# A change to a kernel

A Trainium2 kernel in Tile for eight cores. Each change is traced through the code before it is run; then its result is given, and at the end why.

## The inputs

From the reference program:

~~~python
D_MODEL = 1024
BATCH = 1
SEQ = 512
DEPTH = 2
N_META = 16
BLOCK = 128
WINDOW = 128
ATT_HEADS = 8
ATT_KV_HEADS = 2
HEAD_DIM = 64
SSM_HEADS = 16
SSM_HEAD_DIM = 64
SSM_INNER = SSM_HEADS * SSM_HEAD_DIM
SSM_GROUPS = 2
SSM_STATE = 64
SSM_CONV = 4
CONF_DIM = D_MODEL
CONF_KERNEL = 31
D_FF = 4 * D_MODEL
EPS = 1e-6
LN_EPS = 1e-5
Q_W = ATT_HEADS * HEAD_DIM
KV_W = ATT_KV_HEADS * HEAD_DIM
BC_W = SSM_GROUPS * SSM_STATE
XBC_W = SSM_INNER + 2 * BC_W
S_Q = Q_W
S_K = S_Q + KV_W
S_V = S_K + KV_W
S_Z = S_V + SSM_INNER
S_XBC = S_Z + XBC_W
IN_W = S_XBC + SSM_HEADS
MIX_W = Q_W + SSM_INNER
N_EVEN = (DEPTH + 1) // 2
N_ODD = DEPTH // 2
FRONT_PAD = BLOCK - N_META
kernel_name = "hybrid_swa_ssd_conformer_trunk"
~~~

The reference program's inputs, by name, type and shape, before any split over the cores:

~~~text
x: bfloat16 [1, 512, 1024]
meta_tokens: bfloat16 [16, 1024]
mix_norm_even: bfloat16 [1, 1024]
w_in: bfloat16 [1, 1024, 3088]
ssm_conv_w: bfloat16 [1, 4, 1280]
ssm_conv_b: bfloat16 [1, 1280]
dt_bias: bfloat16 [1, 16]
a_log: bfloat16 [1, 16]
d_skip: bfloat16 [1, 16]
ssm_norm_w: bfloat16 [1, 1024]
q_norm: bfloat16 [1, 64]
k_norm: bfloat16 [1, 64]
sinks: bfloat16 [1, 8]
w_out: bfloat16 [1, 1536, 1024]
mix_norm_odd: bfloat16 [1, 1024]
pw1_w: bfloat16 [1, 1024, 2048]
pw1_b: bfloat16 [1, 2048]
dw_w: bfloat16 [1, 31, 1024]
dw_b: bfloat16 [1, 1024]
ln_g: bfloat16 [1, 1024]
ln_b: bfloat16 [1, 1024]
pw2_w: bfloat16 [1, 1024, 1024]
pw2_b: bfloat16 [1, 1024]
mlp_norm: bfloat16 [2, 1024]
w_up: bfloat16 [2, 1024, 4096]
w_down: bfloat16 [2, 4096, 1024]
~~~

## The kernel

This version passes the check below.

~~~python
import numpy as np
import ml_dtypes
import concourse.bass as bass
from concourse import mybir
BF = mybir.dt.bfloat16
F32 = mybir.dt.float32
AF = mybir.ActivationFunctionType
OP = mybir.AluOpType
AX = mybir.AxisListType
EPS = 1e-6
LN_EPS = 1e-5
NEG = -1e30
ALL = ("core_a", "core_b", "hbm")
G8 = [list(range(8))]
def input_shard_spec():
    return {
        "dt_bias": (None, ALL),
        "a_log": (None, ALL),
        "d_skip": (None, ALL),
        "sinks": (None, ALL),
        "ssm_norm_w": (None, ALL),
        "w_out": (None, None, ALL),
        "mix_norm_odd": (None, ALL),
        "dw_w": (None, None, ALL),
        "dw_b": (None, ALL),
        "ln_g": (None, ALL),
        "ln_b": (None, ALL),
        "pw2_w": (None, None, ALL),
        "pw2_b": (None, ALL),
        "mlp_norm": (None, ALL),
        "w_up": (None, None, ALL),
        "w_down": (None, ALL, None),
    }
C_ID, C_TRI, C_ONE, C_BLK, C_SEL, C_DIST = 0, 128, 256, 384, 512, 768
D_M1, D_CUR, D_PREV, D_M2, D_M0 = 0, 17, 145, 273, 290
D_TC, D_TP, D_TM = 435, 563, 691
D_END = 963
C_END = C_DIST + D_END
BIG = 1e30
def _consts():
    c = np.zeros((128, C_END), np.float32)
    p = np.arange(128)[:, None]
    f = np.arange(128)[None, :]
    c[:, C_ID:C_ID + 128] = p == f
    c[:, C_TRI:C_TRI + 128] = p <= f
    c[:, C_ONE:C_ONE + 128] = 1.0
    c[:, C_BLK:C_BLK + 128] = np.where((p // 64) == (f // 64), 1.0 / 64, 0)
    c[0:4, C_SEL:C_SEL + 128] = 1.0
    c[4:8, C_SEL + 128:C_SEL + 256] = 1.0
    d = np.zeros((128, D_END), np.float32)
    j16 = np.arange(16)[None, :]
    cur = np.where(p >= f, p - f, BIG)
    prev = np.where(f > p, p + 128 - f, BIG)
    m0 = np.where(p >= j16, np.minimum(p - j16, 128), BIG)
    m1 = np.minimum(p + 16 - j16, 128)
    d[:, D_M1:D_M1 + 16] = m1
    d[:, D_CUR:D_CUR + 128] = cur
    d[:, D_PREV:D_PREV + 128] = prev
    d[:, D_M2:D_M2 + 16] = 128
    d[:, D_M0:D_M0 + 16] = m0
    d[:, D_TC - 128:D_TC] = cur.T
    d[:, D_TC:D_TC + 128] = cur.T
    d[:, D_TP:D_TP + 128] = prev.T
    d[0:16, D_TM:D_TM + 16] = m0[0:16].T
    d[0:16, D_TM + 16:D_TM + 144] = m1.T
    d[0:16, D_TM + 144:D_TM + 272] = 128
    c[:, C_DIST:C_END] = d
    return c.astype(ml_dtypes.bfloat16)
R_CWX, R_CWB, R_CBX, R_CBB, R_SN, R_QK, R_GO, R_GM = 0, 4, 8, 9, 10, 11, 12, 13
R_BA, R_BG, R_DWB, R_LNG, R_LNB, R_P2B, R_DW = 15, 16, 17, 18, 19, 20, 21
DBG = False
class Half:
    pass
def kernel(tc, ins, outs):
    nc = tc.nc
    out = outs[0]
    V, S, T, P, D = nc.vector, nc.scalar, nc.tensor, nc.gpsimd, nc.sync
    ctab = nc.inline_tensor(_consts(), name="ctab")
    ptab = nc.inline_tensor(
        np.stack([[-(2.0 ** -(h + 1)), 0.0] for h in range(8)]).astype(np.float32), name="ptab")
    pid_s = nc.sync.partition_id()
    pid_a = nc.scalar.partition_id()
    pid_p = nc.gpsimd.partition_id()
    def grp(pid):
        return pid // 4
    from contextlib import ExitStack
    with ExitStack() as es:
        W = es.enter_context(tc.sbuf_pool(name="wts", bufs=1))
        K = es.enter_context(tc.sbuf_pool(name="keep", bufs=1))
        X = es.enter_context(tc.sbuf_pool(name="tmp", bufs=2))
        RX = es.enter_context(tc.sbuf_pool(name="rx", bufs=3))
        PM = es.enter_context(tc.psum_pool(name="pm", bufs=3))
        PA = es.enter_context(tc.psum_pool(name="pa", bufs=2))
        PS = es.enter_context(tc.psum_pool(name="ps", bufs=2))
        PT = es.enter_context(tc.psum_pool(name="pt", bufs=1))
        def dbg(name, ap, shape, dt):
            if DBG:
                t = nc.dram_tensor("dbg_" + name, list(shape), dt)
                nc.sync.dma_start(out=t[tuple(slice(None) for _ in shape)], in_=ap)
        def after(later, earlier, sync=False):
            cls = mybir.DependencyClass.Sync if sync else mybir.DependencyClass.NoSync
            tc.add_manual_dep(later.ins, earlier.ins.name, mybir.DependencyInfo(cls, mybir.DependencyReason.DATA), reason="order")
        xt = K.tile([80, 1024], BF, name="xt")
        x2 = ins["x"][0]
        D.dma_start(out=xt[0:32, :], in_=x2[bass.ds(pid_s * 32, 32), :])
        D.dma_start(out=xt[32:64, :], in_=x2[bass.ds(pid_s * 32 + 256, 32), :])
        S.dma_start(out=xt[64:80, :], in_=ins["meta_tokens"][:, :])
        ct = W.tile([128, C_END], BF, name="ct")
        S.dma_start(out=ct[:, 0:128], in_=ctab[:, 0:128])
        gT = K.tile([128, 8], BF, name="gT")
        S.dma_start(out=gT[:], in_=ins["mix_norm_even"][0].rearrange("(k p) -> p k", p=128))
        ident, tri = ct[:, C_ID:C_ID + 128], ct[:, C_TRI:C_TRI + 128]
        ones, blk64 = ct[:, C_ONE:C_ONE + 128], ct[:, C_BLK:C_BLK + 128]
        ec = K.tile([128, 4], F32, name="ec")
        V.memset(ec[:, 0:2], EPS)
        V.memset(ec[:, 2:3], LN_EPS)
        V.memset(ec[:, 3:4], 43.0)
        c43 = ec[:, 3:4]
        S.add_instruction(mybir.InstLoadActFuncSet(act_func_set_id=6, name=nc.get_next_instruction_name(), engine=S.engine))
        def power(o, i, scale, p, bias=None):
            S.activation(o, i, AF.Ln, scale=scale, bias=ec[0:i.shape[0], 0:1] if bias is None else bias)
            return S.activation(o, o, AF.Exp, scale=p)
        win = W.tile([128, 8, 578], BF, name="win")
        wi = ins["w_in"][0].rearrange("(k p) c -> p k c", p=128)
        g_s = grp(pid_s)
        offs = [(0, 768 + pid_s * 128, 128), (128, 1792 + pid_s * 128, 128), (256, 2816 + g_s * 64, 64),
                (320, 2944 + g_s * 64, 64), (384, pid_s * 64, 64), (448, 512 + g_s * 64, 64),
                (512, 640 + g_s * 64, 64), (576, 3072 + pid_s * 2, 2)]
        def load_win(idx, gate=None):
            for o, src, w in [offs[i] for i in idx]:
                d = D.dma_start(out=win[:, :, o:o + w], in_=wi[:, :, bass.ds(src, w)])
                if gate is not None:
                    after(d, gate, sync=True)
        load_win((4, 5, 6, 7))
        junk = K.tile([80, 1024], BF, name="junk")
        ssx = K.tile([80, 4], F32, name="ssx")
        S.activation(junk[:, 0:560], xt[:, 0:560], AF.Square, accum_out=ssx[:, 0:1])
        V.scalar_tensor_tensor(junk[:, 560:], xt[:, 560:], 1.0, xt[:, 560:], OP.mult, OP.mult, accum_out=ssx[:, 1:2])
        V.tensor_scalar(ssx[:, 2:3], ssx[:, 1:2], 1.0 / 1024, EPS, OP.mult, OP.add)
        power(ssx[:, 3:4], ssx[:, 0:1], 1.0 / 1024, -0.5, bias=ssx[:, 2:3])
        dgx = K.tile([80, 2, 80], BF, name="dgx")
        V.tensor_scalar(dgx[:, 0, :], ident[0:80, 0:80], ssx[:, 3:4], None, OP.mult)
        V.scalar_tensor_tensor(dgx[:, 1, :], ident[0:80, 0:80], ssx[:, 3:4], dgx[:, 0, :], OP.mult, OP.subtract)
        up = [PM.tile([128, 4, 80], F32, name="up", tag="mm") for _ in range(2)]
        for k in range(8):
            for lo in range(2):
                T.matmul(up[k // 4][:, k % 4, :], lhsT=xt[:, k * 128:(k + 1) * 128], rhs=dgx[:, lo, :], start=lo == 0, stop=lo == 1)
        fl = [K.tile([128, 8, 32], BF, name=f"fl{i}") for i in range(2)]
        uT = [K.tile([128, 8, 272], BF, name="uTA", tag="partA"), K.tile([128, 8, 256], BF, name="uTB", tag="partB")]
        def gain_k(j, n):
            return gT[:, 4 * j:4 * j + 4].unsqueeze(2).to_broadcast([128, 4, n])
        for i in range(2):
            for j in range(2):
                v_up = V.tensor_tensor(fl[i][:, 4 * j:4 * j + 4, :], up[j][:, :, 32 * i:32 * i + 32], gain_k(j, 32), OP.mult)
        for j in range(2):
            V.tensor_tensor(uT[0][:, 4 * j:4 * j + 4, 0:16], up[j][:, :, 64:80], gain_k(j, 16), OP.mult)
        def ag(stream, dst, src, pattern="R p f -> S p R f", kind="repeat"):
            with tc.collective(replica_groups=G8, shared_outs=[dst], sems=1, stream=stream) as cc:
                (recv,) = cc.sems
                inc = cc.remote_dma_broadcast_einops(dst, src, remote_sem=recv, **{kind: pattern})
                cc.wait_inc(recv, inc, acquire=[dst])
        def rs(stream, dst, src):
            with tc.collective(replica_groups=G8, shared_outs=[dst], shared_ins=[src], sems=1, stream=stream) as cc:
                (recv,) = cc.sems
                inc = cc.remote_dma_broadcast_einops(dst, src, remote_sem=recv, reduce="R p S f -> S p f", op=OP.add)
                cc.wait_inc(recv, inc, acquire=[dst], acquire_for_writing=[src])
        H = []
        for i in range(2):
            h = Half()
            h.i = i
            h.s = "AB"[i]
            h.nt = (272, 256)[i]
            h.t0 = (0, 272)[i]
            h.blk = [[(0, 16), (16, 128), (144, 128)], [(0, 128), (128, 128)]][i]
            h.b0 = (0, 3)[i]
            H.append(h)
        dA = uT[0][:, :, 16:272].rearrange("p k (r j) -> p k r j", r=8)
        dB = uT[1][:, :, :].rearrange("p k (r j) -> p k r j", r=8)
        ag("A", dA, fl[0][:], "R p k j -> S p k R j")
        ag("B", dB, fl[1][:], "R p k j -> S p k R j")
        prm = K.tile([64, 128], BF, name="prm")
        g_a = grp(pid_a)
        cw = ins["ssm_conv_w"][0]
        cb = ins["ssm_conv_b"]
        sp = K.tile([128, 8], BF, name="sp")
        tb = K.tile([128, 2], F32, name="tb")
        g_p = grp(pid_p)
        P.dma_start(out=sp[:, 0:2], in_=ins["dt_bias"][0:1, :].to_broadcast([128, 2]))
        P.dma_start(out=sp[:, 2:4], in_=ins["a_log"][0:1, :].to_broadcast([128, 2]))
        S.dma_start(out=ct[:, 128:], in_=ctab[:, 128:])
        S.dma_start(out=prm[R_CWX:R_CWX + 4, :], in_=cw[:, bass.ds(pid_a * 128, 128)])
        S.dma_start(out=prm[R_CWB:R_CWB + 4, 0:64], in_=cw[:, bass.ds(g_a * 64 + 1024, 64)])
        S.dma_start(out=prm[R_CWB:R_CWB + 4, 64:128], in_=cw[:, bass.ds(g_a * 64 + 1152, 64)])
        small = [
            (prm[R_QK:R_QK + 1, 0:64], ins["q_norm"][:, :]),
            (prm[R_QK:R_QK + 1, 64:128], ins["k_norm"][:, :]),
            (prm[R_CBX:R_CBX + 1, :], cb[:, bass.ds(pid_p * 128, 128)]),
            (prm[R_CBB:R_CBB + 1, 0:64], cb[:, bass.ds(g_p * 64 + 1024, 64)]),
            (prm[R_CBB:R_CBB + 1, 64:128], cb[:, bass.ds(g_p * 64 + 1152, 64)]),
            (prm[R_SN:R_SN + 1, :], ins["ssm_norm_w"][:, :]),
            (prm[R_GO:R_GO + 1, :], ins["mix_norm_odd"][:, :]),
            (prm[R_GM:R_GM + 2, :], ins["mlp_norm"][:, :]),
            (sp[:, 4:5], ins["sinks"][0:1, :].to_broadcast([128, 1])),
            (tb[:], ptab[bass.ds(pid_p, 1), :].to_broadcast([128, 2])),
            (sp[0:64, 5:6], ins["d_skip"][0:1, 0:1].to_broadcast([64, 1])),
            (sp[64:128, 5:6], ins["d_skip"][0:1, 1:2].to_broadcast([64, 1])),
        ]
        load_win((2, 3, 1, 0), v_up)
        for o, src in small:
            P.dma_start(out=o, in_=src)
        xr = K.tile([128, 4, 128], BF, name="xr")
        xm = K.tile([16, 128], BF, name="xm")
        prm_late = [
            (R_BA, 1, ins["pw1_b"][:, bass.ds(pid_s * 128, 128)]),
            (R_BG, 1, ins["pw1_b"][:, bass.ds(pid_s * 128 + 1024, 128)]),
            (R_DWB, 1, ins["dw_b"][:, :]), (R_LNG, 1, ins["ln_g"][:, :]), (R_LNB, 1, ins["ln_b"][:, :]),
            (R_P2B, 1, ins["pw2_b"][:, :]),
        ]
        prm2 = K.tile([64, 128], BF, name="prm2")
        woa = W.tile([64, 8, 128], BF, name="woa")
        wos = W.tile([128, 8, 128], BF, name="wos")
        wup = [W.tile([128, 8, 512], BF, name=f"wup{i}") for i in range(2)]
        wdn = [W.tile([128, 4, 1024], BF, name=f"wdn{i}") for i in range(2)]
        wp1 = W.tile([128, 8, 256], BF, name="wp1")
        wp2 = W.tile([128, 8, 128], BF, name="wp2")
        p1 = ins["pw1_w"][0].rearrange("(k p) c -> p k c", p=128)
        def late_loads(gate):
            L = []
            L.append(D.dma_start(out=xr[:], in_=x2[:, bass.ds(pid_s * 128, 128)].rearrange("(b p) d -> p b d", p=128)))
            L.append(D.dma_start(out=xm[:], in_=ins["meta_tokens"][:, bass.ds(pid_s * 128, 128)]))
            L.append(D.dma_start(out=woa[:], in_=ins["w_out"][0, 0:512, :].rearrange("(r p) d -> p r d", p=64)))
            L.append(D.dma_start(out=wos[:], in_=ins["w_out"][0, 512:1536, :].rearrange("(r p) d -> p r d", p=128)))
            def load_mlp(i):
                for j in range(2):
                    L.append(D.dma_start(out=wup[i][:, 4 * j:4 * j + 4, :], in_=ins["w_up"][i, j * 512:j * 512 + 512, :].rearrange("(k p) f -> p k f", p=128)))
                for j in range(2):
                    L.append(D.dma_start(out=wdn[i][:, 2 * j:2 * j + 2, :], in_=ins["w_down"][i, j * 256:j * 256 + 256, :].rearrange("(m p) f -> p m f", p=128)))
            load_mlp(0)
            L.append(D.dma_start(out=prm2[R_DW - R_BA:R_DW - R_BA + 31, :], in_=ins["dw_w"][0]))
            for r, n, src in prm_late:
                L.append(D.dma_start(out=prm2[r - R_BA:r - R_BA + n, :], in_=src))
            L.append(D.dma_start(out=wp1[:, :, 0:128], in_=p1[:, :, bass.ds(pid_s * 128, 128)]))
            L.append(D.dma_start(out=wp1[:, :, 128:256], in_=p1[:, :, bass.ds(pid_s * 128 + 1024, 128)]))
            L.append(D.dma_start(out=wp2[:], in_=ins["pw2_w"][0].rearrange("(k p) d -> p k d", p=128)))
            load_mlp(1)
            for d in L:
                after(d, gate, sync=True)
        spf = K.tile([128, 8], F32, name="spf")
        after(V.tensor_copy(spf[:, 0:4], sp[:, 0:4]), v_up)
        na = K.tile([128, 2], F32, name="na")
        S.activation(na[:], spf[:, 2:4], AF.Exp)
        V.tensor_scalar(na[:], na[:], -1.0, None, OP.mult)
        pp = PT.tile([128, 64], BF, name="pp", tag="pt")
        T.transpose(pp[:, 0:15], prm[0:15, :], ident[0:15, 0:15])
        pc = K.tile([128, 24], F32, name="pc")
        after(V.tensor_copy(pc[:, 0:15], pp[:, 0:15]), v_up)
        def col(r):
            return pc[:, r:r + 1]
        V.tensor_scalar(pc[0:64, R_QK:R_QK + 1], pc[0:64, R_QK:R_QK + 1], 0.125, None, OP.mult)
        nb_ = K.tile([128, 2], F32, name="nb_")
        V.tensor_scalar(nb_[:], pc[:, R_CBX:R_CBX + 2], 43.0, None, OP.add)
        cdx = K.tile([128, 9, 128], BF, name="cdx")
        for i in (4, 5, 6, 7, 0, 1, 2, 3):
            V.tensor_scalar(cdx[:, i, :], ident, col(R_CWX + i), None, OP.mult)
        after(V.tensor_copy(spf[:, 4:6], sp[:, 4:6]), v_up)
        bias = K.tile([128, D_END], BF, name="bias")
        V.tensor_scalar(bias[:], ct[:, C_DIST:C_END], tb[:, 0:1], None, OP.mult)
        for o in (D_M1, D_M2, D_M0):
            V.tensor_copy(bias[:, o + 16:o + 17], sp[:, 4:5])
        sk = K.tile([32, 1], F32, name="sk")
        V.tensor_tensor(sk[:], spf[0:32, 4:5], ident[0:32, 16:17], OP.mult)
        V.tensor_scalar(bias[0:32, D_TM:D_TM + 272], bias[0:32, D_TM:D_TM + 272], sk[:], None, OP.add)
        V.tensor_scalar(cdx[:, 8, :], ident, spf[:, 5:6], None, OP.mult)
        xraw = K.tile([128, 3 + 528], BF, name="xraw")
        braw = K.tile([128, 3 + 528], BF, name="braw")
        V.memset(xraw[:, 0:3], 0.0)
        V.memset(braw[:, 0:3], 0.0)
        kT = K.tile([64, 528], BF, name="kT")
        kM = K.tile([64, 17], BF, name="kM")
        V.memset(kM[:, 16:17], 0.0)
        vt = K.tile([128, 5, 128], BF, name="vt")
        P.memset(vt[:, :, 64:128], 1.0)
        P.memset(vt[0:32, 0, 0:64], 0.0)
        st = K.tile([64, 128], F32, name="st")
        def residual():
            hp = PM.tile([128, 528], BF, name="hp", tag="mm")
            T.transpose(hp[:, 0:16], xm[:], ident[0:16, 0:16])
            for b in range(4):
                T.transpose(hp[:, 16 + b * 128:144 + b * 128], xr[:, b, :], ident)
            for h in H:
                h.h = K.tile([128, h.nt], F32, name=f"h0{h.s}")
                S.copy(h.h[:], hp[:, h.t0:h.t0 + h.nt])
        def sigmoid_of(z, bias43, scale, n, nm, on_act=True):
            e = X.tile([128, 272], F32, name="e" + nm, tag="th")[:, 0:n]
            S.activation(e, z, AF.Relu, bias=bias43, scale=scale)
            S.activation(e, e, AF.Exp, bias=c43, scale=-1.0)
            if on_act:
                S.activation(e, e, AF.Ln, bias=1.0)
                S.activation(e, e, AF.Exp, scale=-1.0)
            else:
                V.tensor_scalar(e, e, 1.0, None, OP.add)
                V.reciprocal(e, e)
            return e
        def silu_from(ps, outs_, n, bias43, fbias, nm):
            e = sigmoid_of(ps, bias43, 1.0, n, nm)
            for o, (p0, p1_) in outs_:
                if fbias is None:
                    V.tensor_tensor(o, ps[p0:p1_], e[p0:p1_], OP.mult)
                else:
                    V.scalar_tensor_tensor(o, ps[p0:p1_], fbias[p0:p1_], e[p0:p1_], OP.add, OP.mult)
        def stage_proj(h):
            nt, u, s = h.nt, uT[h.i], h.s
            nb = len(h.blk)
            def proj(o):
                ps = PM.tile([128, 272], F32, name="mm", tag="mm")
                for k in range(8):
                    T.matmul(ps[:, 0:nt], lhsT=win[:, k, o:o + 128], rhs=u[:, k, :], start=k == 0, stop=k == 7)
                return ps[:, 0:nt]
            ps = proj(384)
            sq = X.tile([128, 272], BF, name="sq", tag="sq")
            S.activation(sq[:, 0:nt], ps, AF.Square)
            ms = PA.tile([128, 512], F32, name="at", tag="at")[:, 0:nt]
            T.matmul(ms, lhsT=blk64, rhs=sq[:, 0:nt], start=True, stop=True)
            rq = X.tile([128, 272], F32, name="rq", tag="rq")
            power(rq[:, 0:nt], ms, 1.0, -0.5)
            h.qT = K.tile([64, 272], BF, name="qT" + s)
            V.scalar_tensor_tensor(h.qT[:, 0:nt], ps[0:64], pc[0:64, R_QK:R_QK + 1], rq[0:64, 0:nt], OP.mult, OP.mult)
            V.scalar_tensor_tensor(kT[:, h.t0:h.t0 + nt], ps[64:128], pc[64:128, R_QK:R_QK + 1], rq[64:128, 0:nt], OP.mult, OP.mult)
            if h.i == 0:
                V.tensor_copy(kM[:, 0:16], kT[:, 0:16])
            h.dt = K.tile([128, 3, 2], F32, name="dt" + s)
            h.ahl = K.tile([128, 3, 4], BF, name="ahl" + s)
            if h.i == 0:
                V.memset(h.dt[:, 0, :], 0.0)
            pv = PS.tile([128, 512], F32, name="sd", tag="sd")[:, 0:66 * nb].rearrange("p (b f) -> p b f", b=nb)
            for c, (o, L) in enumerate(h.blk):
                for k in range(8):
                    T.matmul(pv[0:L, c, :], lhsT=u[:, k, o:o + L], rhs=win[:, k, 512:578], start=k == 0, stop=k == 7)
            if h.i == 0:
                S.copy(vt[0:16, 0, 0:64], pv[0:16, 0, 0:64])
                V.tensor_tensor(h.dt[0:16, 0, :], pv[0:16, 0, 64:66], spf[0:16, 0:2], OP.add)
            S.copy(vt[:, h.b0 + nb - 2:h.b0 + nb, 0:64], pv[:, nb - 2:nb, 0:64])
            V.tensor_tensor(h.dt[:, nb - 2:nb, :], pv[:, nb - 2:nb, 64:66], spf[:, 0:2].unsqueeze(1).to_broadcast([128, 2, 2]), OP.add)
            d = h.dt[:, 0:nb, :]
            e1 = X.tile([128, 3, 2], F32, name="e1", tag="e1")[:, 0:nb, :]
            S.activation(e1, d, AF.Abs)
            S.activation(e1, e1, AF.Exp, scale=-1.0)
            S.activation(e1, e1, AF.Ln, bias=1.0)
            V.scalar_tensor_tensor(d, d, 0.0, e1, OP.max, OP.add)
            ad = X.tile([128, 3, 2], F32, name="ad", tag="ad")[:, 0:nb, :]
            V.tensor_tensor(ad, d, na[:].unsqueeze(1).to_broadcast([128, nb, 2]), OP.mult)
            V.tensor_copy(h.ahl[:, 0:nb, 0:2], ad)
            V.tensor_tensor(h.ahl[:, 0:nb, 2:4], ad, h.ahl[:, 0:nb, 0:2], OP.subtract)
            ps = proj(256)
            h.gate = S.copy(braw[:, 3 + h.t0:3 + h.t0 + nt], ps)
            ps = proj(128)
            V.tensor_copy(xraw[:, 3 + h.t0:3 + h.t0 + nt], ps)
            h.Bt = K.tile([64, 272], BF, name="Bt" + s)
            h.Ct = K.tile([64, 272], BF, name="Ct" + s)
            h.xs = K.tile([128, 272], BF, name="xs" + s)
            ps = PM.tile([128, 272], F32, name="mm", tag="mm")[:, 0:nt]
            for k in range(4):
                T.matmul(ps, lhsT=cdx[:, 4 + k, :], rhs=braw[:, h.t0 + k:h.t0 + k + nt], start=k == 0, stop=k == 3)
            silu_from(ps, [(h.Bt[:, 0:nt], (0, 64)), (h.Ct[:, 0:nt], (64, 128))], nt, nb_[:, 1:2], col(R_CBB), "b")
            ps = PM.tile([128, 272], F32, name="mm", tag="mm")[:, 0:nt]
            for k in range(4):
                T.matmul(ps, lhsT=cdx[:, k, :], rhs=xraw[:, h.t0 + k:h.t0 + k + nt], start=k == 0, stop=k == 3)
            silu_from(ps, [(h.xs[:, 0:nt], (0, 128))], nt, nb_[:, 0:1], col(R_CBX), "x")
            ps = proj(0)
            h.sz = K.tile([128, 272], F32, name="sz" + s)
            silu_from(ps, [(h.sz[:, 0:nt], (0, 128))], nt, c43, None, "z")
        def stage_att(h):
            s, nt = h.s, h.nt
            nb = len(h.blk)
            nm = K.tile([128, 3], BF, name="nm" + s)
            for c, (o, L) in enumerate(h.blk):
                b = h.b0 + c
                q = h.qT[:, o:o + L]
                kc = kT[:, h.t0 + o:h.t0 + o + L]
                if b == 0:
                    pieces, bo = [(kM[:], 17)], D_M0
                elif b == 1:
                    pieces, bo = [(kM[:], 17), (kc, 128)], D_M1
                else:
                    pieces, bo = [(kc, 128), (kT[:, h.t0 + o - 128:h.t0 + o], 128), (kM[:], 17)], D_CUR
                n = sum(x[1] for x in pieces)
                sc = PA.tile([128, 512], F32, name="at", tag="at")
                T.matmul(sc[0:L, 0:n], lhsT=ident[0:L, 0:L], rhs=bias[0:L, bo:bo + n], start=True, stop=True)
                f = 0
                for kk, m in pieces:
                    T.matmul(sc[0:L, f:f + m], lhsT=q, rhs=kk, start=False, stop=True, skip_group_check=True)
                    f += m
                V.tensor_reduce(nm[0:L, c:c + 1], sc[0:L, 0:n], AX.X, OP.max, negate=True)
            sm = PA.tile([128, 512], F32, name="at", tag="at")
            if h.i == 0:
                T.matmul(sm[0:17, 0:nt], lhsT=ident[0:17, 0:17], rhs=bias[0:17, D_TM:D_TM + 272], start=True, stop=True)
            else:
                T.matmul(sm[0:17, 0:nt].rearrange("p (c f) -> p c f", c=2), lhsT=ident[0:17, 0:17],
                         rhs=bias[0:17, D_TM + 144:D_TM + 272].unsqueeze(1).to_broadcast([17, 2, 128]), start=True, stop=True)
            T.matmul(sm[0:17, 0:nt], lhsT=kM[:], rhs=h.qT[:, 0:nt], start=False, stop=True, skip_group_check=True)
            slots = []
            for c, (o, L) in enumerate(h.blk):
                if h.b0 + c >= 1:
                    slots.append((c, o, 0))
                if h.b0 + c >= 2:
                    slots.append((c, o, 1))
            ns = len(slots)
            sT = PA.tile([128, 512], F32, name="at", tag="at")
            if h.i == 0:
                T.matmul(sT[:, 0:384], lhsT=ident, rhs=bias[:, D_TC - 128:D_TC + 256], start=True, stop=True)
            else:
                T.matmul(sT[:, 0:512].rearrange("p (c f) -> p c f", c=2), lhsT=ident,
                         rhs=bias[:, D_TC:D_TC + 256].unsqueeze(1).to_broadcast([128, 2, 256]), start=True, stop=True)
            for i, (c, o, p) in enumerate(slots):
                k0 = h.t0 + o - 128 * p
                T.matmul(sT[:, i * 128:i * 128 + 128], lhsT=kT[:, k0:k0 + 128], rhs=h.qT[:, o:o + 128],
                         start=False, stop=True, skip_group_check=True)
            f = 0
            for c, (o, L) in enumerate(h.blk):
                npc = min(h.b0 + c, 2)
                T.matmul(sm[0:17, o:o + L], lhsT=nm[0:L, c:c + 1].to_broadcast([L, 17]), rhs=ident[0:L, 0:L],
                         start=False, stop=True, skip_group_check=True)
                if npc:
                    T.matmul(sT[:, f:f + 128 * npc].rearrange("p (c f) -> p c f", c=npc), lhsT=nm[:, c:c + 1].to_broadcast([128, 128]),
                             rhs=ident.unsqueeze(1).to_broadcast([128, npc, 128]), start=False, stop=True, skip_group_check=True)
                    f += 128 * npc
            pT = X.tile([128, 512], BF, name="pT", tag="pT")
            pM = X.tile([32, 272], BF, name="pM", tag="pM")
            S.activation(pM[0:17, 0:nt], sm[0:17, 0:nt], AF.Exp)
            S.activation(pT[:, 0:128 * ns], sT[:, 0:128 * ns], AF.Exp)
            ov = PA.tile([128, 512], F32, name="at", tag="at")
            T.matmul(ov[:, 0:nt], lhsT=vt[0:17, 0, :], rhs=pM[0:17, 0:nt], start=True, stop=True)
            for i, (c, o, p) in enumerate(slots):
                T.matmul(ov[:, o:o + 128], lhsT=vt[:, h.b0 + c - p, :], rhs=pT[:, i * 128:i * 128 + 128],
                         start=False, stop=True, skip_group_check=True)
            rr = X.tile([64, 272], F32, name="rr", tag="rr")
            V.reciprocal(rr[:, 0:nt], ov[64:128, 0:nt])
            h.att = K.tile([64, 272], BF, name="att" + s)
            V.tensor_tensor(h.att[:, 0:nt], ov[0:64, 0:nt], rr[:, 0:nt], OP.mult)
            h.rxa = K.tile([64, 8, h.nt], BF, name="rxa" + s)
            ag(s, h.rxa[:], h.att[:, 0:nt])
            dbg("att" + s, h.att[:, 0:nt], [64, nt], BF)
            dbg("q" + s, h.qT[:, 0:nt], [64, nt], BF)
        def stage_ssd(h):
            s, nt = h.s, h.nt
            y = PM.tile([128, 272], F32, name="mm", tag="mm")
            T.matmul(y[:, 0:nt], lhsT=cdx[:, 8, :], rhs=h.xs[:, 0:nt], start=True, stop=True)
            groups = [[0], [1, 2]] if h.i == 0 else [[0, 1]]
            for g in groups:
                nc_ = len(g)
                L = h.blk[g[0]][1]
                o0 = h.blk[g[0]][0]
                c0 = g[0]
                first = h.i == 0 and c0 == 0
                bc = PS.tile([128, 512], F32, name="sd", tag="sd")[:, 0:nc_ * 2 * L].rearrange("p (c h l) -> p c h l", c=nc_, h=2)
                for i in range(nc_):
                    for hd in range(2):
                        for lo in range(2):
                            T.matmul(bc[:, i, hd, :], lhsT=h.ahl[0:L, c0 + i, 2 * lo + hd:2 * lo + hd + 1].to_broadcast([L, 128]),
                                     rhs=tri[0:L, 0:L], start=lo == 0, stop=lo == 1)
                cbp = PS.tile([128, 512], F32, name="sd", tag="sd")
                for lo in range(2):
                    T.matmul(cbp[0:L, 256:256 + 2 * nc_].rearrange("p (c h) -> p c h", c=nc_), lhsT=tri[0:L, 0:L],
                             rhs=h.ahl[0:L, c0:c0 + nc_, 2 * lo:2 * lo + 2], start=lo == 0, stop=lo == 1)
                nac = X.tile([128, 4], F32, name="nac", tag="nac")
                V.tensor_scalar(nac[0:L, 0:2 * nc_], cbp[0:L, 256:256 + 2 * nc_], -1.0, None, OP.mult)
                E = X.tile([128, 2, 2, 128], F32, name="E", tag="E")[:, 0:nc_, :, 0:L]
                for i in range(nc_):
                    for hd in range(2):
                        V.tensor_scalar(E[0:L, i, hd, :], bc[0:L, i, hd, :], nac[0:L, 2 * i + hd:2 * i + hd + 1], 0.0, OP.add, OP.min)
                S.activation(E[0:L], E[0:L], AF.Exp)
                Ec = X.tile([64, 2, 2, 128], F32, name="Ec", tag="Ec")[:, 0:nc_, :, 0:L]
                S.activation(Ec, bc[0:64], AF.Exp)
                for i in range(nc_):
                    o = o0 + i * L
                    T.matmul(cbp[0:L, i * 128:i * 128 + L], lhsT=h.Bt[:, o:o + L], rhs=h.Ct[:, o:o + L], start=True, stop=True)
                cbm = X.tile([128, 2, 128], F32, name="cbm", tag="cbm")[:, 0:nc_, 0:L]
                V.tensor_tensor(cbm[0:L], cbp[0:L, 0:256].rearrange("p (c l) -> p c l", c=2)[:, 0:nc_, 0:L],
                                tri[0:L, 0:L].unsqueeze(1).to_broadcast([L, nc_, L]), OP.mult)
                Wt = X.tile([128, 2, 2, 128], BF, name="Wt", tag="Wt")[:, 0:nc_, :, 0:L]
                V.tensor_tensor(Wt[0:L], E[0:L], cbm[0:L].unsqueeze(2).to_broadcast([L, nc_, 2, L]), OP.mult)
                tp = PS.tile([128, 2, 256], BF, name="sd", tag="sd")
                for i in range(nc_):
                    o = o0 + i * L
                    T.transpose(tp[0:L, i, 0:128], h.xs[:, o:o + L], ident)
                    T.transpose(tp[0:L, i, 128:192], h.Bt[:, o:o + L], ident[0:64, 0:64])
                xdt = X.tile([128, 2, 2, 64], BF, name="xdt", tag="xdt")[:, 0:nc_]
                dtb = h.dt[0:L, c0:c0 + nc_, :].unsqueeze(3).to_broadcast([L, nc_, 2, 64])
                V.tensor_tensor(xdt[0:L], tp[0:L, 0:nc_, 0:128].rearrange("p c (h d) -> p c h d", h=2), dtb, OP.mult)
                Bk = X.tile([128, 2, 64], BF, name="Bk", tag="Bk")[:, 0:nc_]
                S.copy(Bk[0:L], tp[0:L, 0:nc_, 128:192])
                xw = X.tile([128, 2, 2, 64], BF, name="xw", tag="xw")[:, 0:nc_]
                V.tensor_tensor(xw[0:L], xdt[0:L], E[0:L, :, :, L - 1:L].to_broadcast([L, nc_, 2, 64]), OP.mult)
                if not first:
                    CE = X.tile([64, 2, 2, 128], BF, name="CE", tag="CE")[:, 0:nc_, :, 0:L]
                    V.tensor_tensor(CE, Ec, h.Ct[:, o0:o0 + nc_ * L].rearrange("p (c l) -> p c l", c=nc_).unsqueeze(2).to_broadcast([64, nc_, 2, L]), OP.mult)
                sp_ = PS.tile([128, 512], F32, name="sd", tag="sd")
                for i in range(nc_):
                    T.matmul(sp_[0:64, i * 128:i * 128 + 128], lhsT=Bk[0:L, i, :], rhs=xw[0:L, i].rearrange("p h d -> p (h d)"), start=True, stop=True)
                for i in range(nc_):
                    o = o0 + i * L
                    for hd in range(2):
                        pr = slice(hd * 64, hd * 64 + 64)
                        T.matmul(y[pr, o:o + L], lhsT=xdt[0:L, i, hd, :], rhs=Wt[0:L, i, hd, :], start=False, stop=True, skip_group_check=True)
                for i in range(nc_):
                    o = o0 + i * L
                    if not first:
                        for hd in range(2):
                            pr = slice(hd * 64, hd * 64 + 64)
                            T.matmul(y[pr, o:o + L], lhsT=self_sb[0][:, pr], rhs=CE[:, i, hd, :], start=False, stop=True, skip_group_check=True)
                    if first:
                        V.tensor_copy(st[:], sp_[0:64, 0:128])
                    else:
                        for hd in range(2):
                            pr = slice(hd * 64, hd * 64 + 64)
                            V.scalar_tensor_tensor(st[:, pr], st[:, pr], Ec[:, i, hd, L - 1:L], sp_[0:64, i * 128 + hd * 64:i * 128 + hd * 64 + 64], OP.mult, OP.add)
                    if not (h.i == 1 and i == nc_ - 1):
                        sb = X.tile([64, 128], BF, name="sb", tag="sb")
                        V.tensor_copy(sb[:], st[:])
                        self_sb[0] = sb
            yz = K.tile([128, 272], F32, name="yz" + s)
            V.tensor_tensor(yz[:, 0:nt], y[:, 0:nt], h.sz[:, 0:nt], OP.mult)
            h.mx = K.tile([128, 272], BF, name="mx" + s)
            S.mul(h.mx[:, 0:nt], yz[:, 0:nt], col(R_SN))
            h.rxs = RX.tile([128, 8, nt], BF, name="rxs" + s, tag="rx" + s)
            ag(s, h.rxs[:], h.mx[:, 0:nt])
            h.ry = ssq_rows(h, yz[:, 0:nt], nt, "y" + s)
            dbg("ssm" + s, h.mx[:, 0:nt], [128, nt], BF)
        self_sb = [None]
        def ssq_rows(h, src, n, nm):
            sq = X.tile([128, 272], BF, name="sq", tag="sq")
            S.activation(sq[:, 0:n], src, AF.Square)
            ps = PT.tile([128, 512], F32, name="pt", tag="pt")
            T.matmul(ps[0:1, 0:n], lhsT=ones[:, 0:1], rhs=sq[:, 0:n], start=True, stop=True)
            pay = K.tile([1, n], BF, name="py" + nm)
            rx = K.tile([8, n], BF, name="ry" + nm)
            S.copy(pay[:], ps[0:1, 0:n])
            ag(h.s, rx[:], pay[:], "R p f -> S (R p) f")
            return rx
        def row_power(rx, n, lhsT, scale, p, tag):
            ps = PT.tile([128, 512], F32, name="pt", tag="pt")
            T.matmul(ps[:, 0:n], lhsT=lhsT, rhs=rx[:, 0:n], start=True, stop=True)
            rb = X.tile([128, 272], F32, name=tag, tag=tag)
            power(rb[:, 0:n], ps[:, 0:n], scale, p)
            return rb
        def send_h(h, gain, blk, nm):
            n = blk[-1][0] + blk[-1][1]
            pay = K.tile([128, n], BF, name="ph" + nm)
            V.tensor_scalar(pay[:], h.h[:], gain, None, OP.mult)
            h.rx = RX.tile([128, 8, n], BF, name="rh" + nm, tag="rx" + h.s)
            ag(h.s, h.rx[:], pay[:])
            h.rq = ssq_rows(h, h.h[:], n, nm)
        def stage_wout(h):
            nt = h.nt
            sel = [ct[0:8, C_SEL + 128 * g:C_SEL + 128 * g + 128] for g in range(2)]
            pa = PM.tile([128, 272], F32, name="mm", tag="mm")[:, 0:nt]
            for r in range(8):
                T.matmul(pa, lhsT=woa[:, r, :], rhs=h.rxa[:, r, :], start=r == 0, stop=r == 7)
            V.tensor_tensor(h.h[:], h.h[:], pa, OP.add)
            ts = []
            for g in range(2):
                rb = row_power(h.ry, nt, sel[g], 1.0 / 512, -0.5, f"rb{g}")
                ps = PM.tile([128, 272], F32, name="mm", tag="mm")[:, 0:nt]
                for r in range(4):
                    T.matmul(ps, lhsT=wos[:, 4 * g + r, :], rhs=h.rxs[:, 4 * g + r, :], start=r == 0, stop=r == 3)
                V.tensor_tensor(rb[:, 0:nt], rb[:, 0:nt], ps, OP.mult)
                V.tensor_tensor(h.h[:], h.h[:], rb[:, 0:nt], OP.add)
        def stage_mlp(h, layer, blk, nm):
            n = blk[-1][0] + blk[-1][1]
            a = X.tile([128, 4, 272], BF, name="a", tag="a")
            for m in range(4):
                ps = PM.tile([128, 272], F32, name="mm", tag="mm")[:, 0:n]
                for k in range(8):
                    T.matmul(ps, lhsT=wup[layer][:, k, m * 128:(m + 1) * 128], rhs=h.rx[:, k, :], start=k == 0, stop=k == 7)
                rl = X.tile([128, 272], F32, name="rl", tag="rl")
                if m % 2 == 0:
                    S.activation(rl[:, 0:n], ps, AF.Relu)
                    S.activation(a[:, m, 0:n], rl[:, 0:n], AF.Square)
                else:
                    V.tensor_scalar(rl[:, 0:n], ps, 0.0, None, OP.max)
                    V.tensor_tensor(a[:, m, 0:n], rl[:, 0:n], rl[:, 0:n], OP.mult)
            part = K.tile([128, 8, n], BF, name="part" + nm, tag="part" + h.s)
            for d in range(8):
                ps = PM.tile([128, 272], F32, name="mm", tag="mm")[:, 0:n]
                for m in range(4):
                    T.matmul(ps, lhsT=wdn[layer][:, m, d * 128:(d + 1) * 128], rhs=a[:, m, 0:n], start=m == 0, stop=m == 3)
                if d % 2 == 0:
                    S.copy(part[:, d, :], ps)
                else:
                    V.tensor_copy(part[:, d, :], ps)
            rbs = row_power(h.rq, n, ones[0:8, :], 1.0 / 1024, -1.0, "rb0")
            red = K.tile([128, n], BF, name="red" + nm)
            rs(h.s, red[:], part[:])
            t = X.tile([128, 272], F32, name="t", tag="t")
            V.tensor_tensor(t[:, 0:n], red[:], rbs[:, 0:n], OP.mult)
            hn = K.tile([128, n], F32, name="hm" + nm)
            V.tensor_tensor(hn[:], h.h[:], t[:, 0:n], OP.add)
            h.h = hn
        for h in H:
            stage_proj(h)
            if h.i == 0:
                late_loads(h.gate)
            stage_att(h)
            stage_ssd(h)
        residual()
        pp2 = PT.tile([128, 64], BF, name="pp2", tag="pt")
        T.transpose(pp2[:, 0:37], prm2[0:37, :], ident[0:37, 0:37])
        pc2 = K.tile([128, 40], F32, name="pc2")
        V.tensor_copy(pc2[:, 0:37], pp2[:, 0:37])
        def col2(r):
            return pc2[:, r - R_BA:r - R_BA + 1]
        half = K.tile([128, 4], F32, name="half")
        V.tensor_scalar(half[:, 0:1], col2(R_BG), 43.0, None, OP.add)
        V.tensor_scalar(half[:, 2:3], col2(R_LNB), 43.0, None, OP.add)
        dwd = K.tile([128, 31, 128], BF, name="dwd")
        for k in range(31):
            V.tensor_scalar(dwd[:, k, :], ident, col2(R_DW + k), None, OP.mult)
        gl = K.tile([128, 30 + 528], BF, name="gl")
        V.memset(gl[:, 0:30], 0.0)
        B2 = [(0, 128), (128, 128)]
        onef = K.tile([8, 128], F32, name="onef")
        V.memset(onef[:], 1.0)
        for h in H:
            stage_wout(h)
            dbg("h1" + h.s, h.h[:], [128, h.nt], F32)
            send_h(h, col(R_GM), h.blk, "1" + h.s)
        for h in H:
            stage_mlp(h, 0, h.blk, "1" + h.s)
            dbg("h2" + h.s, h.h[:], [128, h.nt], F32)
            send_h(h, col(R_GO), h.blk, "2" + h.s)
        def stage_conf1(h):
            n = h.nt
            rbs = row_power(h.rq, n, ones[0:8, :], 1.0 / 1024, -0.5, "rb0")
            pg = PM.tile([128, 272], F32, name="mm", tag="mm")[:, 0:n]
            for k in range(8):
                T.matmul(pg, lhsT=wp1[:, k, 128:256], rhs=h.rx[:, k, :], start=k == 0, stop=k == 7)
            pa = PM.tile([128, 272], F32, name="mm", tag="mm")[:, 0:n]
            for k in range(8):
                T.matmul(pa, lhsT=wp1[:, k, 0:128], rhs=h.rx[:, k, :], start=k == 0, stop=k == 7)
            gg = X.tile([128, 272], F32, name="gg", tag="gg")[:, 0:n]
            V.tensor_tensor(gg, pg, rbs[:, 0:n], OP.mult)
            th = sigmoid_of(gg, half[:, 0:1], 1.0, n, "g")
            aa = X.tile([128, 272], F32, name="aa", tag="aa")[:, 0:n]
            V.tensor_tensor(aa, pa, rbs[:, 0:n], OP.mult)
            V.scalar_tensor_tensor(gl[:, 30 + h.t0:30 + h.t0 + n], aa, col2(R_BA), th, OP.add, OP.mult)
            ps = PM.tile([128, 272], F32, name="mm", tag="mm")[:, 0:256]
            t1 = (16, 272)[h.i]
            for k in range(31):
                T.matmul(ps, lhsT=dwd[:, k, :], rhs=gl[:, t1 + k:t1 + k + 256], start=k == 0, stop=k == 30)
            h.c = K.tile([128, 256], BF, name="c" + h.s)
            S.activation(h.c[:], ps, AF.Identity, bias=col2(R_DWB))
            sq = X.tile([128, 272], BF, name="sq", tag="sq")
            S.activation(sq[:, 0:256], h.c[:], AF.Square)
            pst = PT.tile([128, 512], F32, name="pt", tag="pt")
            T.matmul(pst[0:1, 0:256], lhsT=ones[:, 0:1], rhs=h.c[:], start=True, stop=True)
            T.matmul(pst[0:1, 256:512], lhsT=ones[:, 0:1], rhs=sq[:, 0:256], start=True, stop=True)
            pay = X.tile([1, 512], F32, name="pl" + h.s, tag="E")
            rx = X.tile([8, 512], F32, name="rl" + h.s, tag="Ec")
            S.copy(pay[:], pst[0:1, :])
            ag(h.s, rx[:], pay[:], "R p f -> S (R p) f")
            pm = PA.tile([128, 512], F32, name="at", tag="at")
            T.matmul(pm[:], lhsT=onef[:], rhs=rx[:], start=True, stop=True)
            mean = X.tile([128, 272], F32, name="rb0", tag="rb0")[:, 0:256]
            V.tensor_scalar(mean, pm[:, 0:256], 1.0 / 1024, None, OP.mult)
            m2 = X.tile([128, 272], F32, name="rb1", tag="rb1")[:, 0:256]
            S.activation(m2, pm[:, 0:256], AF.Square, scale=1.0 / 1024)
            V.scalar_tensor_tensor(m2, pm[:, 256:512], 1.0 / 1024, m2, OP.mult, OP.subtract)
            V.tensor_scalar(m2, m2, 0.0, None, OP.max)
            power(m2, m2, 1.0, -0.5, bias=ec[:, 2:3])
            t = X.tile([128, 272], F32, name="gg", tag="gg")[:, 0:256]
            V.tensor_tensor(t, h.c[:], mean, OP.subtract)
            V.tensor_tensor(t, t, m2, OP.mult)
            th = sigmoid_of(t, half[:, 2:3], col2(R_LNG), 256, "l")
            V.tensor_scalar(t, t, col2(R_LNG), col2(R_LNB), OP.mult, OP.add)
            sv = K.tile([128, 256], BF, name="sv" + h.s)
            V.tensor_tensor(sv[:], t, th, OP.mult)
            h.rxc = RX.tile([128, 8, 256], BF, name="rxc" + h.s, tag="rx" + h.s)
            ag(h.s, h.rxc[:], sv[:], "R p f -> S p R f")
        def stage_conf2(h):
            ps = PM.tile([128, 272], F32, name="mm", tag="mm")[:, 0:256]
            for r in range(8):
                T.matmul(ps, lhsT=wp2[:, r, :], rhs=h.rxc[:, r, :], start=r == 0, stop=r == 7)
            o = 16 if h.i == 0 else 0
            hn = K.tile([128, 256], F32, name="hc" + h.s)
            V.scalar_tensor_tensor(hn[:], ps, col2(R_P2B), h.h[:, o:o + 256], OP.add, OP.add)
            h.h = hn
        for h in H:
            stage_conf1(h)
        for h in H:
            stage_conf2(h)
            dbg("h3" + h.s, h.h[:], [128, 256], F32)
            send_h(h, pc[:, R_GM + 1:R_GM + 2], B2, "3" + h.s)
        for h in H:
            stage_mlp(h, 1, B2, "3" + h.s)
            hb16 = K.tile([128, 256], BF, name="hf" + h.s)
            S.copy(hb16[:], h.h[:])
            tp = PA.tile([128, 2, 128], BF, name="at", tag="at")
            for b in range(2):
                T.transpose(tp[:, b, :], hb16[:, b * 128:(b + 1) * 128], ident)
            fo = K.tile([128, 2, 128], BF, name="fo" + h.s)
            V.tensor_copy(fo[:], tp[:])
            ro = RX.tile([128, 2, 8, 128], BF, name="ro" + h.s, tag="rx" + h.s)
            ag(h.s, ro[:], fo[:], "R p b j -> S p b R j")
            t0 = h.i * 256
            D.dma_start(out=out[0, t0:t0 + 256, :].rearrange("(b p) d -> p b d", p=128), in_=ro[:].rearrange("p b r j -> p b (r j)"))
~~~

## The check

Each version is built for the chip and then run in the instruction-level simulator with its race detector on. The run must end, and the outputs must be finite and agree with the reference within bounds. A version can fail by a data race, a semaphore race, a deadlock, NaN or inf, wrong values, a read of memory that it has not written, or a refusal by the build. The simulator fills memory that was never written with NaN and refuses most reads of bytes that still belong to an earlier tile. Tile gives a tile its slot at its first write; tiles of one tag take their slots in the order in which the code first writes them, while other ready work may be reordered; a deadlock over slots is found when the kernel is built.

## Change 1, to the kernel above

~~~diff
--- before.py
+++ after.py
@@ -228,6 +228,9 @@
             L = []
             L.append(D.dma_start(out=xr[:], in_=x2[:, bass.ds(pid_s * 128, 128)].rearrange("(b p) d -> p b d", p=128)))
             L.append(D.dma_start(out=xm[:], in_=ins["meta_tokens"][:, bass.ds(pid_s * 128, 128)]))
+            L.append(D.dma_start(out=prm2[R_DW - R_BA:R_DW - R_BA + 31, :], in_=ins["dw_w"][0]))
+            for r, n, src in prm_late:
+                L.append(D.dma_start(out=prm2[r - R_BA:r - R_BA + n, :], in_=src))
             L.append(D.dma_start(out=woa[:], in_=ins["w_out"][0, 0:512, :].rearrange("(r p) d -> p r d", p=64)))
             L.append(D.dma_start(out=wos[:], in_=ins["w_out"][0, 512:1536, :].rearrange("(r p) d -> p r d", p=128)))
             def load_mlp(i):
@@ -236,9 +239,6 @@
                 for j in range(2):
                     L.append(D.dma_start(out=wdn[i][:, 2 * j:2 * j + 2, :], in_=ins["w_down"][i, j * 256:j * 256 + 256, :].rearrange("(m p) f -> p m f", p=128)))
             load_mlp(0)
-            L.append(D.dma_start(out=prm2[R_DW - R_BA:R_DW - R_BA + 31, :], in_=ins["dw_w"][0]))
-            for r, n, src in prm_late:
-                L.append(D.dma_start(out=prm2[r - R_BA:r - R_BA + n, :], in_=src))
             L.append(D.dma_start(out=wp1[:, :, 0:128], in_=p1[:, :, bass.ds(pid_s * 128, 128)]))
             L.append(D.dma_start(out=wp1[:, :, 128:256], in_=p1[:, :, bass.ds(pid_s * 128 + 1024, 128)]))
             L.append(D.dma_start(out=wp2[:], in_=ins["pw2_w"][0].rearrange("(k p) d -> p k d", p=128)))
@@ -565,11 +565,14 @@
                     T.matmul(ps, lhsT=wos[:, 4 * g + r, :], rhs=h.rxs[:, 4 * g + r, :], start=r == 0, stop=r == 3)
                 V.tensor_tensor(rb[:, 0:nt], rb[:, 0:nt], ps, OP.mult)
                 V.tensor_tensor(h.h[:], h.h[:], rb[:, 0:nt], OP.add)
-        def stage_mlp(h, layer, blk, nm):
-            n = blk[-1][0] + blk[-1][1]
+        def psum_mm(i):
+            pool, tag = ((PM, "mm"), (PS, "sd"))[i % 2]
+            return pool.tile([128, 512], F32, name=tag, tag=tag)
+        def stage_up(h, layer, n):
             a = X.tile([128, 4, 272], BF, name="a", tag="a")
+            h.a = a
             for m in range(4):
-                ps = PM.tile([128, 272], F32, name="mm", tag="mm")[:, 0:n]
+                ps = psum_mm(m)[:, 0:n]
                 for k in range(8):
                     T.matmul(ps, lhsT=wup[layer][:, k, m * 128:(m + 1) * 128], rhs=h.rx[:, k, :], start=k == 0, stop=k == 7)
                 rl = X.tile([128, 272], F32, name="rl", tag="rl")
@@ -579,30 +582,29 @@
                 else:
                     V.tensor_scalar(rl[:, 0:n], ps, 0.0, None, OP.max)
                     V.tensor_tensor(a[:, m, 0:n], rl[:, 0:n], rl[:, 0:n], OP.mult)
+        def stage_down(h, layer, n, nm):
+            a = h.a
             part = K.tile([128, 8, n], BF, name="part" + nm, tag="part" + h.s)
             for d in range(8):
-                ps = PM.tile([128, 272], F32, name="mm", tag="mm")[:, 0:n]
+                ps = psum_mm(d)[:, 0:n]
                 for m in range(4):
                     T.matmul(ps, lhsT=wdn[layer][:, m, d * 128:(d + 1) * 128], rhs=a[:, m, 0:n], start=m == 0, stop=m == 3)
                 if d % 2 == 0:
                     S.copy(part[:, d, :], ps)
                 else:
                     V.tensor_copy(part[:, d, :], ps)
-            rbs = row_power(h.rq, n, ones[0:8, :], 1.0 / 1024, -1.0, "rb0")
-            red = K.tile([128, n], BF, name="red" + nm)
-            rs(h.s, red[:], part[:])
+            h.rbs = row_power(h.rq, n, ones[0:8, :], 1.0 / 1024, -1.0, "rb0")
+            h.red = K.tile([128, n], BF, name="red" + nm)
+            rs(h.s, h.red[:], part[:])
+        def stage_res(h, n, nm):
+            red, rbs = h.red, h.rbs
             t = X.tile([128, 272], F32, name="t", tag="t")
             V.tensor_tensor(t[:, 0:n], red[:], rbs[:, 0:n], OP.mult)
             hn = K.tile([128, n], F32, name="hm" + nm)
             V.tensor_tensor(hn[:], h.h[:], t[:, 0:n], OP.add)
             h.h = hn
-        for h in H:
-            stage_proj(h)
-            if h.i == 0:
-                late_loads(h.gate)
-            stage_att(h)
-            stage_ssd(h)
-        residual()
+        stage_proj(H[0])
+        late_loads(H[0].gate)
         pp2 = PT.tile([128, 64], BF, name="pp2", tag="pt")
         T.transpose(pp2[:, 0:37], prm2[0:37, :], ident[0:37, 0:37])
         pc2 = K.tile([128, 40], F32, name="pc2")
@@ -614,20 +616,12 @@
         V.tensor_scalar(half[:, 2:3], col2(R_LNB), 43.0, None, OP.add)
         dwd = K.tile([128, 31, 128], BF, name="dwd")
         for k in range(31):
-            V.tensor_scalar(dwd[:, k, :], ident, col2(R_DW + k), None, OP.mult)
+            P.tensor_scalar(dwd[:, k, :], ident, col2(R_DW + k), None, OP.mult)
         gl = K.tile([128, 30 + 528], BF, name="gl")
         V.memset(gl[:, 0:30], 0.0)
         B2 = [(0, 128), (128, 128)]
         onef = K.tile([8, 128], F32, name="onef")
         V.memset(onef[:], 1.0)
-        for h in H:
-            stage_wout(h)
-            dbg("h1" + h.s, h.h[:], [128, h.nt], F32)
-            send_h(h, col(R_GM), h.blk, "1" + h.s)
-        for h in H:
-            stage_mlp(h, 0, h.blk, "1" + h.s)
-            dbg("h2" + h.s, h.h[:], [128, h.nt], F32)
-            send_h(h, col(R_GO), h.blk, "2" + h.s)
         def stage_conf1(h):
             n = h.nt
             rbs = row_power(h.rq, n, ones[0:8, :], 1.0 / 1024, -0.5, "rb0")
@@ -643,6 +637,7 @@
             aa = X.tile([128, 272], F32, name="aa", tag="aa")[:, 0:n]
             V.tensor_tensor(aa, pa, rbs[:, 0:n], OP.mult)
             V.scalar_tensor_tensor(gl[:, 30 + h.t0:30 + h.t0 + n], aa, col2(R_BA), th, OP.add, OP.mult)
+        def stage_conv(h):
             ps = PM.tile([128, 272], F32, name="mm", tag="mm")[:, 0:256]
             t1 = (16, 272)[h.i]
             for k in range(31):
@@ -658,6 +653,9 @@
             rx = X.tile([8, 512], F32, name="rl" + h.s, tag="Ec")
             S.copy(pay[:], pst[0:1, :])
             ag(h.s, rx[:], pay[:], "R p f -> S (R p) f")
+            h.rxl = rx
+        def stage_ln(h):
+            rx = h.rxl
             pm = PA.tile([128, 512], F32, name="at", tag="at")
             T.matmul(pm[:], lhsT=onef[:], rhs=rx[:], start=True, stop=True)
             mean = X.tile([128, 272], F32, name="rb0", tag="rb0")[:, 0:256]
@@ -684,14 +682,7 @@
             hn = K.tile([128, 256], F32, name="hc" + h.s)
             V.scalar_tensor_tensor(hn[:], ps, col2(R_P2B), h.h[:, o:o + 256], OP.add, OP.add)
             h.h = hn
-        for h in H:
-            stage_conf1(h)
-        for h in H:
-            stage_conf2(h)
-            dbg("h3" + h.s, h.h[:], [128, 256], F32)
-            send_h(h, pc[:, R_GM + 1:R_GM + 2], B2, "3" + h.s)
-        for h in H:
-            stage_mlp(h, 1, B2, "3" + h.s)
+        def stage_out(h):
             hb16 = K.tile([128, 256], BF, name="hf" + h.s)
             S.copy(hb16[:], h.h[:])
             tp = PA.tile([128, 2, 128], BF, name="at", tag="at")
@@ -703,3 +694,50 @@
             ag(h.s, ro[:], fo[:], "R p b j -> S p b R j")
             t0 = h.i * 256
             D.dma_start(out=out[0, t0:t0 + 256, :].rearrange("(b p) d -> p b d", p=128), in_=ro[:].rearrange("p b r j -> p b (r j)"))
+        def mixer(h):
+            stage_att(h)
+            stage_ssd(h)
+        def wout(h):
+            stage_wout(h)
+            dbg("h1" + h.s, h.h[:], [128, h.nt], F32)
+            send_h(h, col(R_GM), h.blk, "1" + h.s)
+        def mlp0(h):
+            stage_up(h, 0, h.nt)
+            stage_down(h, 0, h.nt, "1" + h.s)
+        def res0(h):
+            stage_res(h, h.nt, "1" + h.s)
+            dbg("h2" + h.s, h.h[:], [128, h.nt], F32)
+            send_h(h, col(R_GO), h.blk, "2" + h.s)
+        def pw2(h):
+            stage_conf2(h)
+            dbg("h3" + h.s, h.h[:], [128, 256], F32)
+            send_h(h, pc[:, R_GM + 1:R_GM + 2], B2, "3" + h.s)
+        def mlp1(h):
+            stage_up(h, 1, 256)
+            stage_down(h, 1, 256, "3" + h.s)
+        def res1(h):
+            stage_res(h, 256, "3" + h.s)
+            stage_out(h)
+        A, B = H
+        mixer(A)
+        stage_proj(B)
+        residual()
+        wout(A)
+        mixer(B)
+        mlp0(A)
+        wout(B)
+        res0(A)
+        mlp0(B)
+        stage_conf1(A)
+        res0(B)
+        stage_conv(A)
+        stage_conf1(B)
+        stage_ln(A)
+        stage_conv(B)
+        pw2(A)
+        stage_ln(B)
+        mlp1(A)
+        pw2(B)
+        res1(A)
+        mlp1(B)
+        res1(B)
~~~

### Trace

1. Hunks in order.
 - late_loads: the seven prm2 DMAs move ahead of woa, wos and the MLP weights, with the same gate.
 - psum_mm: alternates PM "mm" (3 slots) and PS "sd" (2 slots), tile [128,512] F32.
 - stage_mlp splits into stage_up (h.a, tag "a"), stage_down (part, h.rbs, h.red) and stage_res.
 - The loop over H goes. stage_proj(H[0]), late_loads and the pp2/pc2/half/dwd/gl/onef setup now come before stage_att(A).
 - The 31 dwd products go from V to P.
 - stage_conf1 splits into stage_conf1, stage_conv and stage_ln, with h.rxl in tag "Ec".
 - stage_out becomes a function.
 - A hand-written interleaving of A and B closes the file.

2. Is prm2 whole before `T.transpose(pp2[:, 0:37], prm2[0:37, :], ...)`? `R_DW - R_BA` is 6, so dw_w fills rows 6..36. prm_late fills rows 0..5 (15..20 minus 15). That makes 37 rows, all written by DMAs traced earlier in `late_loads(H[0].gate)`. The gate is `h.gate = S.copy(braw...)` inside stage_proj(A), which has already been called. pc2 columns 0..36 are copied from pp2, and half reads columns 1 and 4. Every byte has a writer.

3. Can the early pp2 close a cycle? PT has one bank. Its order is now pp, pp2, then ssq_rows of ssd(A). pp2 is released by the V copy to pc2, which needs only the prm2 DMAs, which need only the gate copy. The gate needs stage_proj(A)'s matmuls and the win loads. Those use PM, PA and PS, and no PT tile. The SP queue ahead of these DMAs holds xr and xm behind the same gate, and win loads behind v_up. Nothing points back to pp2.

4. Is `P.tensor_scalar(dwd[:, k, :], ident, col2(R_DW + k), None, OP.mult)` legal on GpSimd? Output dwd is SBUF bf16, ident is SBUF bf16, and col2 is a [128,1] F32 column of pc2, a K tile in SBUF. The PSUM prohibition in the Trainium skill's PSUM page is respected, since pp2 itself is read by V. The warning in its GPSIMD page about cores reading partitions written by another core does not bite: ident comes from DMA, pc2 from V, and each product stays in its own partitions. Products k=0, 15 and 30 write separate 128-column slices; stage_conv reads columns k=0..30. Tile tracks the P to T dependency. The P queue before them holds small DMAs, the sends of the first `ag` on each stream and the vt memsets, none waiting on a later stage.

5. PSUM: psum_mm tiles are 512×4 = 2048 bytes, one bank. Banks are 3+2+2+1 = 8, unchanged. In stage_up m=0 takes mm, m=1 sd, m=2 mm, m=3 sd. In stage_down d=0 takes mm and d=7 sd. Each tile is read out by S or V within its trip. Does mlp0(A) meet live sd tiles of ssd(B)? mixer(B) comes earlier in the code, and its last sd tile sp_ is finished by the st update. y(B) in mm is finished by yz. The stage_ssd sequence bc, cbp, tp, sp_ still has at most two unreleased at each allocation: bc ends with Ec, cbp with cbm. residual's hp takes one mm slot after y(A) ended, and is copied out at once by S.

6. Tag "rb0", two slots, now held across stages. Code order of allocations:
 - wout(A) has two groups but only g=0 uses rb0: slot 0.
 - mlp0(A) h.rbs: slot 1.
 - wout(B): slot 0, free since wout(A)'s last add.
 - res0(A) reads slot 1.
 - mlp0(B) h.rbs: a free slot.
 - conf1(A): the other slot.
 - res0(B) reads the slot of mlp0(B).
 - conf1(B): a free slot.
 - ln(A): a free slot, after conf1(A)'s reads.
 - ln(B): a free slot.
 - mlp1(A): a free slot.
 - res1(A) reads it, then mlp1(B): a free slot.

 No allocation precedes the last read of the tile it replaces, so neither a stale read nor a slot cycle follows. "rb1" is used only in wout and ln, and each use ends in its stage.

7. Other held tiles. h.a is consumed by the stage_down directly after its stage_up. "Ec": conv(A) makes rx A and ln(A) reads it before conv(B) makes rx B, with two slots besides. "E": pay ends at its ag. "sb": self_sb from ssd(A) chunk 2 lives across wout(A) to ssd(B). Only ssd allocates "sb", and ssd(B) makes its new sb after reading the old one for i=0, so two slots suffice.

8. Tags "partA" and "partB" have one slot. part1A follows uTA, whose last reader is stage_proj(A). part1B is first written in mlp0(B), and uTB's last reader is stage_proj(B), earlier. part3A follows part1A, which `acquire_for_writing=[src]` in rs hands back. RX tag "rxA": rxs, rh1, rh2, rxc, rh3, ro over three slots. rxc reuses rxs, last read in wout(A); rh3 reuses rh1, last read in mlp0(A); ro reuses rh2, last read in conf1(A). B has the same list.

9. Attributes. mlp0 uses h.rx and h.rq set by send_h in wout. conf1 uses those from res0; mlp1 those from pw2. Could mlp1(A) run before pw2(A)? The list puts pw2(A), ln(B), mlp1(A). h.h for both halves is set by residual(), before wout(A). stage_res(A) reads h.h from wout, n=272; conf2 takes `h.h[:, 16:272]` for A and 0:256 for B. The suffixes "1A" and "3A" keep the K names distinct.

10. Convolution history: conv(A) reads gl columns 16 to 301, with k=30 covering 46..301. The memset gives 0..29 and conf1(A) gives 30..301. conv(B) reads 272..557, with 302..557 from conf1(B). The list has conf1(A), conv(A), conf1(B), conv(B). Complete.

11. Collectives. On stream A the order stays uT, att, mx, ry, ph1, row sums, rs, ph2, row sums, LN sums, rxc, ph3, row sums, rs, ro. B is alike, and all eight cores trace the same list. No waits were removed: every ag and rs keeps its wait_inc. Could one stream wait on the other through a slot? Every slot's release precedes the next claim in code order, so that order is itself a schedule that finishes.

12. Earlier mixer data: stage_att(B) reads kT columns 144..271 from proj(A) and vt blocks from both projections, all traced before it. braw and xraw borders at t0=272 come from proj(A).

13. Weighing: no fault was found. The riskiest access is res0's read of h.rbs after another half's wout has claimed "rb0". The call order closes it: `res0(A)` stands before `mlp0(B)`, so two slots cover it. What uncertainty remains lies in the GpSimd form of tensor_scalar and in cross-stream collectives. The forecast is a pass.

Verdict before the run: it passes the check (chance of passing: 86 in 100).

### Result

The version passed the check.

## Why change 1 passed

A near version produced NaN or inf:

~~~text
concourse.bass_interp.WorkerFailure: Worker process crashed during simulation: 1 (exit code 1), 2 (exit code 1), 3 (exit code 1), 4 (exit code 1), 5 (exit code 1), 6 (exit code 1), 7 (exit code 1), 8 (exit code 1)
Worker 1 raised bass_rust.NonfiniteError: pp2_268 has 4736 nan elements, 100%
(The other workers' errors are in this exception's `raised`, and on stderr.)
~~~

From that version to this one:

~~~diff
--- before.py
+++ after.py
@@ -604,4 +604,6 @@
             V.tensor_tensor(hn[:], h.h[:], t[:, 0:n], OP.add)
             h.h = hn
+        stage_proj(H[0])
+        late_loads(H[0].gate)
         pp2 = PT.tile([128, 64], BF, name="pp2", tag="pt")
         T.transpose(pp2[:, 0:37], prm2[0:37, :], ident[0:37, 0:37])
@@ -718,6 +720,4 @@
             stage_out(h)
         A, B = H
-        stage_proj(A)
-        late_loads(A.gate)
         mixer(A)
         stage_proj(B)
~~~

The weakest place is the early small-parameter block. `T.transpose(pp2[:, 0:37], prm2[0:37, :], ident[0:37, 0:37])` reads all 37 rows of prm2, and only the DMAs inside `late_loads` write them: dw_w into rows 6..36, `prm_late` into rows 0..5. Tile makes a read wait only for writes traced before it. In this version `stage_proj(H[0])` and `late_loads(H[0].gate)` stand directly above the transpose, so it waits for those DMAs.

In the near version the same two calls stood after `A, B = H`, below the transpose. No write to prm2 had been traced yet, so the transpose had nothing to wait for and read unwritten memory. The message fits: `pp2_268 has 4736 nan elements, 100%`, and 128 × 37 = 4736, the whole transposed result. The later DMAs could only be ordered behind that read.

The original kernel was safe because its loop called `late_loads` at `h.i == 0` before this block. The call cannot move higher than `stage_proj(H[0])`, since `h.gate = S.copy(braw` is set there. The deciding rule is from the code's trace order and Tile's read-after-write tracking; the message confirms it.

The trace in hindsight. The forecast was right. Step 2 decided it: it asked whether prm2 is whole before the transpose and closed that by the call order of `late_loads(H[0].gate)`, the very lines the near version had lower down. Step 3 adds that the early position cannot form a cycle through PT, whose next user is `ssq_rows`. Recounts hold: 31 + 6 = 37 rows, the ten "rb0" claims over two slots, gl columns 46..301 and 302..557 at k=30. The pass settles, in the simulator, the doubts step 13 left open: the GpSimd `tensor_scalar` form and the interleaved collectives of A and B. Behaviour on a chip was not run.

To carry over. When setup code is hoisted in a Tile kernel, check that every DMA filling the tiles it reads is still traced above the first read; a load traced later gives that read nothing to wait for.
